# A change to a kernel

A Trainium2 kernel in Tile. Each change is traced through the code before it is run; then its result is given, and at the end why.

## The inputs

From the reference program:

~~~python
D_MODEL = 1024
BATCH = 1
SEQ = 1024
DEPTH = 1
DEC_BATCH = 8
DEC_SEQ = 4
PAST_LEN = 8192
PAGE_SIZE = 128
MLSTM_WIDTH = D_MODEL // 2
MLSTM_HEADS = 4
MLSTM_DH = MLSTM_WIDTH // MLSTM_HEADS
MLSTM_CHUNK = 64
SGU_WIDTH = D_MODEL // 4
SGU_HEADS = 4
SGU_DH = SGU_WIDTH // SGU_HEADS
SGU_CHUNK = 128
POOL_WIDTH = D_MODEL - MLSTM_WIDTH - SGU_WIDTH
POOL_WINDOWS = (2, 4, 8, 16)
POOL_GROUPS = len(POOL_WINDOWS)
POOL_DG = POOL_WIDTH // POOL_GROUPS
POOL_BUF = max(POOL_WINDOWS) - 1
PEER_HEADS = 8
PEER_NKEYS = 128
PEER_EXPERTS = PEER_NKEYS ** 2
PEER_TOPK = 16
PEER_DQ = 256
PEER_DK = PEER_DQ // 2
PEER_BLOCK = 128
ALPHA = (2 * DEPTH) ** 0.25
BETA = (8 * DEPTH) ** -0.25
LN_EPS = 1e-5
IN_COLS = 4 * MLSTM_WIDTH + 2 * MLSTM_HEADS + 2 * SGU_WIDTH + POOL_WIDTH
IN_SPLITS = [int(s) for s in np.cumsum([MLSTM_WIDTH] * 4 + [2 * MLSTM_HEADS] + [SGU_WIDTH] * 2 + [POOL_WIDTH])[:-1]]
kernel_name = 'hymba_mlstm_sgu_pool_peer_deepnorm_step'
~~~

The reference program's inputs, by name, type and shape:

~~~text
x_prompt: float32 [1, 1024, 1024]
x_sample: float32 [8, 4, 1024]
state_mlstm_C: float32 [1, 8, 4, 128, 128]
state_mlstm_n: float32 [1, 8, 4, 128]
state_mlstm_m: float32 [1, 8, 4]
state_pool: float32 [1, 8, 15, 256]
c_prompt: float32 [1, 1024]
c_sample: float32 [8, 1024]
w_ada: float32 [1, 1024, 6144]
b_ada: float32 [1, 6144]
w_in: float32 [1, 1024, 2824]
b_gate: float32 [1, 8]
mh_g: float32 [1, 512]
sgu_g: float32 [1, 256]
sgu_b: float32 [1, 256]
w_s: float32 [1, 4, 128, 128]
b_s: float32 [1, 4, 128]
w_pool: float32 [1, 4, 64, 64]
pool_scale: float32 [1, 256]
w_o: float32 [1, 1024, 1024]
ln1_g: float32 [1, 1024]
ln1_b: float32 [1, 1024]
w_pq: float32 [1, 1024, 2048]
peer_keys: float32 [1, 8, 2, 128, 128]
peer_u: float32 [1, 16384, 1024]
peer_v: float32 [1, 16384, 1024]
ln2_g: float32 [1, 1024]
ln2_b: float32 [1, 1024]
~~~

## The kernel

This version passes the check below. Parts that the changes do not touch are left out, as marked.

~~~python
from contextlib import ExitStack
import concourse.bass as bass
import concourse.tile as tile
from concourse import mybir
from concourse._compat import with_exitstack
F32 = mybir.dt.float32
F16 = mybir.dt.float16
BF16 = mybir.dt.bfloat16
I32 = mybir.dt.int32
U32 = mybir.dt.uint32
U16 = mybir.dt.uint16
AF = mybir.ActivationFunctionType
ALU = mybir.AluOpType
AX = mybir.AxisListType
P = 128
D = 1024
KD = D // P
NT = 8
NS = 32
NB = 8
H = 4
DH = 128
EPS = 1e-5
ALPHA = 2.0 ** 0.25
FAR = 1.0e4
LOW = -3.0e38
BUFS = {"ws": 3, "x": 2, "s": 6, "h": 8, "w": 3, "t": 4, D: 1, D // 2: 2}
LAG = 4
AHEAD = {}
AHEAD_U, AHEAD_V, AHEAD_F = 500, 500, 4000
PHASES = (
    (None, {"g_main": 1.0, "g_even": 0.7, "g_odd": 0.7, "g_mixed": 0.5, "g_routed": 0.5, "g_gather": 0.7}),
    (("routed", 0), {"g_main": 1.0, "g_even": 0.6, "g_odd": 0.6, "g_mixed": 0.6, "g_routed": 0.6, "g_gather": 0.5}),
    ("build", {"g_gates": 0.7, "g_even": 0.5, "g_odd": 0.5, "g_mixed": 0.5, "g_routed": 0.5, "g_gather": 0.7}),
    ("late", {"g_gather": 0.8}),
)
NROW = 7
MB = 2.78
GATHERED = (0, 1, 6, 7, NT)
DENSE = (2, 3, 4, 5)
PASSES = [0, 1], [2, 3, 4, 5, 6, 7, 8]
FRONT = [0, 1], [2, 3], [4, 5], [6]
BACK = [7, NT],
ND = len(DENSE) * P
TB = 32
BB = 16
NL = 6
GROUP = 4
SW, SU, SV, SG_, SC = 2.0 ** 8, 2.0 ** 8, 2.0 ** 6, 2.0 ** 12, 0.25
CANDS = [(j, 16 // (j + 1)) for j in range(16)]
NCAND = sum(n for _, n in CANDS)
def _cand_blocks():
    blocks, o, j = [], 0, 0
    while j < 16:
        w = 16 // (j + 1)
        n = 1
        while j + n < 16 and 16 // (j + n + 1) == w:
            n += 1
        blocks.append((j, n, w, o))
        o += n * w
        j += n
    return blocks
@with_exitstack
def kernel_body(ctx: ExitStack, tc: tile.TileContext, A, O):
    nc = tc.nc
    mm, tr = nc.tensor.matmul, nc.tensor.transpose
    V, S = nc.vector, nc.scalar
    small = ctx.enter_context(tc.tile_pool(name="small", bufs=1))
    dram = ctx.enter_context(tc.tile_pool(name="dram", bufs=1, space=bass.MemoryType.DRAM))
    psum = ctx.enter_context(tc.tile_pool(name="psum", bufs=1, space=bass.MemoryType.PSUM))
    class Scope:
        def __init__(self, name, side=None):
            self.cm = tc.tile_pool(name=name, bufs=1, side=side)
            self.pool = self.cm.__enter__()
        def close(self):
            self.cm.__exit__(None, None, None)
        def tile(self, name, shape, dtype=F32, bufs=1, tag=None):
            return self.pool.tile(list(shape), dtype, name=name, tag=tag or name, bufs=bufs)
    cur = {"front": Scope("front"), "proj": Scope("proj"), "rows": Scope("rows", "right")}
    def fin(name, n=D):
        if "fin" in cur:
            return cur["fin"].tile(name, (P, n), F32, BUFS[n], f"fin{n}")
        return xslab(name, (P, n)) if n == D else stream(name, (P, n))
    def run(*parts):
        busy = [0.0, 0.0, 0.0]
        parts = [[0.0, i, g, None] for i, g in enumerate(parts)]
        now = 0.0
        late = False
        while parts:
            if "late" in ready and not late:
                late = True
                now = max(busy)
                for x in parts:
                    x[0] = now
            p = min(x for x in parts if x[3] is None or x[3] in ready)
            if p[3] is not None:
                p[0], p[3] = max(p[0], now), None
            now = p[0]
            ahead = AHEAD.get(p[2].__name__, 0)
            tc.cur_priority -= ahead
            c = next(p[2], "end")
            tc.cur_priority += ahead
            if c == "end":
                parts.remove(p)
            elif c[0] == "wait":
                p[3] = c[1]
            else:
                end = now
                for e in range(3):
                    if c[e]:
                        busy[e] = max(busy[e], now) + c[e]
                        end = max(end, busy[e])
                p[0] += (end - now) * next(w for k, w in reversed(PHASES) if k is None or k in ready).get(p[2].__name__, 1.0)
    def xslab(name, shape=(P, D), dtype=F32):
        return cur["front"].tile(name, shape, dtype, BUFS["x"], "x")
    def slab(name, shape=(P, D), dtype=F32):
        return cur["front"].tile(name, shape, dtype, BUFS["s"], "s")
    def stream(name, shape=(P, D)):
        return cur["front"].tile(name, shape, F32, BUFS["ws"], "ws")
    def half(name, shape=(P, 528), dtype=F32):
        return cur["front"].tile(name, shape, dtype, BUFS["h"], "h")
    W = {}
    def bank(name, shape=(P, 512)):
        return psum.tile(list(shape), F32, name=name, tag="f", bufs=6)
    def keep(name, shape, dtype=F32, bufs=1):
        return small.tile(list(shape), dtype, name=name, tag=name, bufs=bufs)
    def work(name, shape, dtype=F32, bufs=1):
        return cur["front"].tile(name, shape, dtype, bufs)
    def load(name, src, dtype=F32, alloc=None):
        t = (alloc or work)(name, src.shape, dtype)
        nc.sync.dma_start(t, src)
        return t
    ada_d = dram.tile([9, 6 * D], F32, name="ada_d")
    ycat_d = dram.tile([NT + 1, P, KD, P], F32, name="ycat_d")
    G_d = dram.tile([ND // TB, P, P, TB], F32, name="G_d")
    qkvo_d = dram.tile([NT + 1, P, 4, 512], F32, name="qkvo_d")
    xd_d = dram.tile([len(DENSE), P, 2, KD, P], F16, name="xd_d")
    x1_d = dram.tile([NT + 1, P, D], F32, name="x1_d")
    x2_d = dram.tile([NT + 1, P, D], F32, name="x2_d")
    SH2, G1, SC2, G2 = 2048, 3072, 4096, 5120
    cT = half("cT", (P, KD, 32))
    nc.sync.dma_start(cT, A["cT"])
    ident = load("ident", A["ident"], alloc=keep)
    ce = half("ce", (P, KD, 32))
    S.activation(ce, cT, AF.Exp, scale=-1.0)
    V.tensor_scalar(ce, ce, 1.0, None, op0=ALU.add)
    V.reciprocal(ce, ce)
    V.tensor_mul(cT, cT, ce)
    adaT = work("adaT", [P, 4, 4, 9])
    GB = keep("GB", [P, 2, KD])
    held = {}
    def g_ada(bi):
        cols = [c0 + e for c0 in ((0, 1024), (3072, 2048), (4096, 5120))[bi] for e in (0, 512)]
        ps = bank("ps_ada")
        ab = held[bi] = stream("adab", (P, 512))
        for q in range(4):
            nc.sync.dma_start(ab[32 * q:32 * q + 32, :], A["b_ada"][0:1, cols[q]:cols[q] + 512].to_broadcast([32, 512]))
        if bi == 2:
            gb = stream("ln1", (P, 2, 512))
            for e, nm in enumerate(("ln1_g", "ln1_b")):
                for q in range(2):
                    nc.sync.dma_start(gb[32 * q:32 * q + 32, e, :], A[nm][0:1, q * 512:q * 512 + 512].to_broadcast([32, 512]))
        for k in range(KD):
            w = []
            for j in range(2):
                s = slab("wada")
                nc.sync.dma_start(s, A["w_ada"][k * P:(k + 1) * P, cols[2 * j]:cols[2 * j] + 1024])
                w.append(s)
            for q in range(4):
                mm(ps[32 * q:32 * q + 32, :], lhsT=cT[:, k, :], rhs=w[q // 2][:, (q % 2) * 512:(q % 2) * 512 + 512],
                   start=(k == 0), stop=(k == KD - 1), skip_group_check=True)
            yield 1.2, 0, 1.05 * MB
        V.tensor_add(ab, ps, ab)
        def by_channel(b):
            pt = bank("ps_adaT", (P, 4, P))
            for j in range(4):
                tr(pt[:, j, :], b[:, j * P:(j + 1) * P], ident)
            return pt
        if bi == 0:
            V.tensor_scalar(ab[64:128, :], ab[64:128, :], 1.0, None, op0=ALU.add)
            S.activation(adaT, by_channel(ab).rearrange("p j (q c) -> p j q c", q=4)[:, :, :, 0:9], AF.Copy)
        elif bi == 2:
            sc, sh = ab[0:64, :], held[1][0:64, :]
            V.tensor_scalar(sc, sc, 1.0, None, op0=ALU.add)
            V.tensor_mul(gb[0:64, 1, :], gb[0:64, 1, :], sc)
            V.tensor_add(sh, sh, gb[0:64, 1, :])
            V.tensor_mul(sc, sc, gb[0:64, 0, :])
            for e, b in enumerate((ab, held[1])):
                pt = by_channel(b)
                for q in range(2):
                    V.tensor_copy(GB[:, e, 4 * q:4 * q + 4], pt[:, :, 32 * q])
                for q in range(4):
                    c0 = (2 - e) * 2048 + q * 512
                    nc.sync.dma_start(ada_d[0:9, c0:c0 + 512], b[32 * q:32 * q + 9, :])
            held.clear()
        ready.add(("ada", bi))
        yield 0.6, 0.6, 0
    def load_block(c0, w=512, split=True):
        kk = 2048 // w
        r = [[], []] if split else [[]]
        for i in range(0, KD, kk):
            if not split:
                u = cur["proj"].tile("w", (P, kk, w), F32, BUFS["w"])
                nc.sync.dma_start(u, A["w_in"][i * P:(i + kk) * P, c0:c0 + w].rearrange("(k p) c -> p k c", p=P))
                r[0] += [u[:, k, :] for k in range(kk)]
                continue
            u = cur["proj"].tile("w", (P, 2, kk, w), F16, BUFS["w"])
            for j in range(0, kk, kk // 2):
                f = slab("wf", (P, kk // 2, w))
                k0 = (i + j) * P
                nc.sync.dma_start(f, A["w_in"][k0:k0 + kk // 2 * P, c0:c0 + w].rearrange("(k p) c -> p k c", p=P))
                h = u[:, 0, j:j + kk // 2, :]
                S.activation(h, f, AF.Copy, scale=SW)
                V.scalar_tensor_tensor(out=u[:, 1, j:j + kk // 2, :], in0=f, scalar=SW, in1=h, op0=ALU.mult, op1=ALU.subtract)
            for e in range(2):
                r[e] += [u[:, e, k, :] for k in range(kk)]
        return r
    def product(out, t, w, cs=None):
        n = NS if t == NT else P
        ps = ((0, 0),) if len(w) == 1 else ((0, 0), (0, 1), (1, 0))
        for i, (a, b) in enumerate(ps):
            for k in range(KD):
                x = X_[t][a][:, k, :n]
                y = w[b][k] if cs is None else w[b][k][:, cs]
                mm(out, lhsT=x if cs is None else y, rhs=y if cs is None else x, start=(i + k == 0),
                   stop=(i == len(ps) - 1 and k == KD - 1))
    C = {}
    def load_consts():
        W["g"] = load("w_g", A["w_g"])
        for nm in ("bgT", "cmask", "cmask_s", "id4", "mhgT", "mneg_s", "keep_s", "bmask_s"):
            C[nm] = load(nm, A[nm])
        ones = C["ones"] = work("ones4", [4, P])
        V.memset(ones, 1.0)
        o1 = C["ones1"] = work("ones1", [P, 1])
        V.memset(o1, 1.0)
        V.memset(Cst, 0.0)
    def load_mix_consts():
        mt = cur["proj"].tile
        C["band"] = load("band", A["band0"], alloc=mt)
        for nm in ("bandp", "band_s", "bandb_s", "psT", "wpool", "wsT", "wsT_s"):
            C[nm] = load(nm, A[nm], alloc=mt)
        for nm in ("sgu_g", "sgu_b"):
            C[nm] = mt(nm, [P, 256])
            nc.sync.dma_start(C[nm], A[nm].to_broadcast([P, 256]))
        for nm, n in (("wsT", P), ("wsT_s", NS)):
            nc.gpsimd.affine_select(out=C[nm], in_=C[nm], pattern=[[0, 4], [1, n]], compare_op=ALU.is_ge, fill=0.0,
                                    base=0, channel_multiplier=-1)
        for nm, n in (("bs", P), ("bs_s", NS)):
            b = C[nm] = mt(nm, [P, 2, n])
            for e in range(2):
                for c in range(2):
                    nc.sync.dma_start(b[64 * e:64 * e + 64, c, :], A[nm][2 * c + e:2 * c + e + 1, :].to_broadcast([64, n]))
    Cst = work("Cst", [P, H, 132])
    m_prev = {}
    pin = {}
    Y_ = {}
    top = {}
    ready = set()
    X_ = {}
    def modulated(t):
        n = NS if t == NT else P
        X = xslab("X", (P, KD, n))
        if t < NT:
            nc.sync.dma_start(X, A["xT"][t])
            for k in range(KD):
                S.activation(X[:, k, :], X[:, k, :], AF.Identity, scale=adaT[:, k % 4, 2 + k // 4, 0:1],
                             bias=adaT[:, k % 4, k // 4, 0:1])
        else:
            nc.sync.dma_start(X, A["xT_s"])
            for k in range(KD):
                x3 = X[:, k, :].rearrange("p (b i) -> p b i", b=NB)
                for a, op in ((1, ALU.mult), (0, ALU.add)):
                    V.tensor_tensor(out=x3, in0=x3,
                                    in1=adaT[:, k % 4, 2 * a + k // 4, 1:9].unsqueeze(2).to_broadcast([P, NB, 4]), op=op)
        pg = bank("pg", (P, 8))
        for k in range(KD):
            mm(pg[:n, :], lhsT=X[:, k, :n], rhs=W["g"][:, k, :], start=(k == 0), stop=(k == KD - 1))
        S.activation(gates[:n, t, :], pg[:n, :], AF.Copy)
        X_[t] = [X]
        if t not in PASSES[0]:
            d = cur["proj"].tile(f"X{t}", (P, 2, KD, n), F16)
            X_[t] = [d[:, 0], d[:, 1]]
            S.activation(d[:, 0], X, AF.Copy)
            V.tensor_sub(d[:, 1], X, d[:, 0])
    def rstd_of(mv, n, g, eps=EPS):
        v = mv[:n, :, 1]
        ve = keep("ve", [P, 4], bufs=2)[:n, :g]
        y = keep("vy", [P, 4], bufs=2)[:n, :g]
        y2 = keep("vy2", [P, 4], bufs=2)[:n, :g]
        V.tensor_scalar(ve, v, eps, None, op0=ALU.add)
        V.tensor_scalar(y.bitcast(I32), ve.bitcast(I32), 1, None, op0=ALU.arith_shift_right)
        V.tensor_scalar(y.bitcast(I32), y.bitcast(I32), -1.0, float(0x5F3759DF), op0=ALU.mult, op1=ALU.add)
        for i in range(4):
            V.tensor_mul(y2, y, y)
            V.tensor_mul(y2, y2, ve)
            V.tensor_scalar(y2, y2, -0.5, 1.5, op0=ALU.mult, op1=ALU.add)
            V.tensor_mul(v if i == 3 else y, y, y2)
    def heads(a):
        return a.rearrange("p (h c) -> p h c", h=H)
    def g_proj(t, j, w):
        n = NS if t == NT else P
        f = 1.0 if t in PASSES[0] else 1.0 / SW
        d = half("QKVO"[j]) if t == 0 else cur["proj"].tile("out", (P, 512), F32, 2)
        b = bank("pj")
        dh, bh = heads(d[:, 0:512]), heads(b)
        if j < 2:
            for h in range(H):
                product(bh[:, h, :n], t, w, slice(h * P, h * P + P))
            S.activation(dh[:, :, :n], bh[:, :, :n], AF.Copy, scale=f * DH ** -0.5 if j == 0 else f)
        else:
            product(b[:n], t, w)
            if j == 2 and t == 0:
                d4 = heads(d)
                V.memset(d4[:, :, 128:129], 1.0)
                S.activation(d4[:, :, 0:128], bh, AF.Copy)
            elif j == 2:
                S.activation(d[:n], b[:n], AF.Copy, scale=f)
            else:
                d3 = d[:n, 0:512]
                S.activation(d3, b[:n], AF.Exp, scale=-f)
                S.activation(d3, d3, AF.Ln, bias=1.0)
                S.activation(d3, d3, AF.Exp, scale=-1.0)
        if t == 0:
            held[j, "qkvo"] = d
# ... lines 325 to 332 left out
    def g_rec(t):
# ... lines 334 to 339 left out
        L = n // nb
        if t == 0:
            qT, kT, VT, SG = (held.pop((j, "qkvo")) for j in range(4))
            VT = heads(VT)
# ... lines 344 to 355 left out
        R = work("rows", [4, 6, P], bufs=1)
        ri, lf, rb, ra, rm, t0 = (R[:, i, :n] for i in range(6))
        RT = work("rowsT", [4, 4, P], bufs=1)
# ... lines 359 to 409 left out
        TT = work("TT", [P, 4, 4], bufs=2)
# ... lines 411 to 414 left out
        WP = half("WP", (P, H, P))
# ... lines 416 to 429 left out
        KW = half("KW", (P, 512))
# ... lines 431 to 433 left out
        HN = half("HN", (P, H, 132))
# ... lines 435 to 469 left out
        if t > 0:
            SG = half("SG")
            nc.sync.dma_start(SG[:n, 0:512], qkvo_d[t, :n, 3, :])
        SG = SG[:n, 0:512]
# ... lines 474 to 493 left out
        Y = y_tile(t, 0)
# ... lines 495 to 500 left out
    def y_tile(t, h):
        if t == 0:
            if t not in Y_:
                Y_[t] = slab("Y", (P, KD, P))
            return Y_[t][:, 4 * h:4 * h + 4, :]
        return half("YA", (P, 4, P)) if h == 0 else heads(cur["proj"].tile("out", (P, 512), F32, 2))
    def y_done(t, h, Y):
        n = NS if t == NT else P
        if t > 0:
            nc.sync.dma_start(ycat_d[t, :, 4 * h:4 * h + 4, :n], Y[:, :, :n])
        ready.add(("y", t, h))
    def g_mixers(t, wvp, wu):
# ... lines 513 to 521 left out
        VN = mt("VN", [P, 4, 64])
# ... lines 523 to 541 left out
        US = mt("US", [P, 2, P])
# ... lines 543 to 567 left out
        PL = mt("PL", [P, 2, P])
        S.activation(PL[:, :, :n], pp[:, :, :n], AF.Copy)
        yield 1.0, 0, 0
        Y = y_tile(t, 1)
# ... lines 572 to 579 left out
        py = bank("py", (P, 2, P))
# ... lines 581 to 587 left out
    def g_state_s(qT, KW, VT, TT, HN, dg):
# ... lines 589 to 597 left out
        for h in range(H):
            CT = xslab("CT_s", (P, NB, P))
# ... lines 600 to 638 left out
    def bc_row(name, col, t, alloc=slab, n=D):
        s = alloc(name)
        if t < NT:
            nc.sync.dma_start(s[:, 0:n], ada_d[0:1, col:col + n].to_broadcast([P, n]))
        else:
            for i in range(4):
                nc.sync.dma_start(s[i:NS:4, 0:n], ada_d[1:9, col:col + n])
        return s
    def par_row(name, c):
        s = fin(name, c.stop - c.start)
        nc.sync.dma_start(s, A[name][:, c].to_broadcast([P, c.stop - c.start]))
        return s
    blocks = _cand_blocks()
    rk = half("rank", (P, 2, 256))
# ... lines 653 to 657 left out
    def ln_rows(z, n):
        st = keep("st", [P, 4, 6], bufs=2)
        mv = keep("mv", [P, 4, 2], bufs=2)
        for e in range(2):
            V.bn_stats(st[:n, e, :], z[:n, e * 512:e * 512 + 512])
        V.bn_aggr(mv[:n, 0, :], st[:n, 0:2, :])
        rstd_of(mv[:, 0:1, :], n, 1)
        V.tensor_scalar(z[:n], z[:n], mv[:n, 0, 0:1], mv[:n, 0, 1:2], op0=ALU.subtract, op1=ALU.mult)
    def g_mix(ts):
        ns = {t: NS if t == NT else P for t in ts}
        py, z = {}, {}
# ... lines 669 to 690 left out
        for t in ts:
# ... lines 692 to 699 left out
            if t < NT:
                x2T = X2[t] = slab("x2T", (P, KD, P))
                for e in range(2):
                    pt = bank("pt", (P, 4, P))
                    for j in range(4):
                        k = 4 * e + j
                        tr(pt[:, j, :], z[t][:, k * P:(k + 1) * P], ident)
                        S.activation(x2T[:, k, :], pt[:, j, :], AF.Identity, scale=GB[:, 0, k:k + 1], bias=GB[:, 1, k:k + 1])
                yield 1.8, 0, 0
            if t in DENSE:
# ... lines 710 to 716 left out
            if t == NT:
                x2T = X2[t] = slab("x2T", (P, KD, P))
                for e in range(2):
                    pt = bank("pt", (P, 4, P))
                    for j in range(4):
                        k = 4 * e + j
                        tr(pt[:, j, :n], z[t][:n, k * P:(k + 1) * P], ident[:n, :n])
                    S.activation(x2T[:, 4 * e:4 * e + 4, :n], pt[:, :, :n], AF.Copy)
                yield 1.8, 0, 0
    def g_route(ts, early=False):
# ... lines 727 to 770 left out
    def g_choice(ts, early=False):
        for t in ts:
# ... lines 773 to 776 left out
            G = top[t][2][:, 1]
# ... lines 778 to 784 left out
    def g_select(t, n, h0, nh):
        TV, TI, rt = top[t]
        a0, a1 = 2 * h0, 2 * (h0 + nh)
        CA = work("CA", [P, 4, NCAND])[:n]
# ... lines 789 to 798 left out
        TF = work("TF", [P, 8, 16], F16)[:n]
        DI = work("DI", [P, 8, 16], F16)[:n]
# ... lines 801 to 803 left out
        PR = slab("PR", (P, 8, 16, 16), F16)[:n]
        S.activation(PR, DI.unsqueeze(3).to_broadcast([n, 8, 16, 16]), AF.Copy)
        yield 0, 1.7, 0
        PV = work("PV", [P, 4, 16])[:n]
        PI = work("PI", [P, 4, 16], U32)[:n]
# ... lines 809 to 816 left out
        IF, G = rt[:n, 0, h0:h0 + nh], rt[:n, 1, h0:h0 + nh]
        V.tensor_tensor(out=G, in0=PV, in1=PV[:, :, 0:1].to_broadcast([n, nh, 16]), op=ALU.subtract)
        PF = work("PF", [P, 2, 4, 16], F16)[:n]
        WK = slab("WK", (P, 2, 4, 16, 16), F16)[:n]
        GE, OF = WK[:, 0], WK[:, 1]
        steps = lambda e: rank[:n, e].unsqueeze(1).to_broadcast([n, nh, 16, 16])
        over = lambda a: a.unsqueeze(2).to_broadcast([n, nh, 16, 16])
        def total(X):
            for k in (8, 4, 2, 1):
                V.tensor_add(X[:, :, 0:k, :], X[:, :, 0:k, :], X[:, :, k:2 * k, :])
# ... lines 827 to 858 left out
    def g_x_split(i, t):
        x2T = X2[t]
        d = slab("xs", (P, 2, KD, P), F16)
        S.activation(d[:, 0], x2T, AF.Copy, scale=scale[:, 0:1])
        V.scalar_tensor_tensor(out=d[:, 1], in0=x2T, scalar=scale[:, 0:1], in1=d[:, 0], op0=ALU.mult, op1=ALU.subtract)
        nc.sync.dma_start(xd_d[i], d)
        yield 0, 1.2, 0.5 * MB
    def g_weights(i, t):
        sc = cur["build"]
        if "rep" not in C:
            C["rep"] = sc.tile("rep", [P, P, BB], F16)
            V.tensor_copy(C["rep"], iota16.unsqueeze(2).to_broadcast([P, P, BB]))
        IF, G = (top[t][2][:, e].rearrange("p h j -> p (h j)") for e in range(2))
        pt = bank("ptg", (P, 2, P))
        tr(pt[:, 0, :], IF, ident)
        tr(pt[:, 1, :], G, ident)
        ix = sc.tile("ix", [P, 2, P], I32)
        V.tensor_copy(ix[:, 0, :], pt[:, 0, :])
        V.tensor_scalar(ix[:, 1, :], ix[:, 0, :], P - 1, None, op0=ALU.bitwise_and)
        V.tensor_scalar(ix[:, 0, :], ix[:, 0, :], 7, None, op0=ALU.arith_shift_right)
        fx = sc.tile("fx", [P, 4, P], F16, 2)
        fl = sc.tile("fl", [P, P], F32, 2)
        V.tensor_copy(fx[:, 0:2, :], ix)
        V.tensor_scalar(fx[:, 2, :], pt[:, 1, :], SG_, None, op0=ALU.mult)
        V.scalar_tensor_tensor(out=fx[:, 3, :], in0=pt[:, 1, :], scalar=SG_, in1=fx[:, 2, :], op0=ALU.mult,
                               op1=ALU.subtract)
        V.tensor_copy(fl, fx[:, 3, :])
        yield 0.4, 1.0, 0
        for b in range(P // BB):
            ab = sc.tile("ab", [P, 3, P, BB], F16, 2)
            f = [fx[:, j, b * BB:b * BB + BB].unsqueeze(1).to_broadcast([P, P, BB]) for j in range(4)]
            eq = sc.tile("eq", [P, P, BB], F16)
            V.tensor_tensor(out=ab[:, 0], in0=C["rep"], in1=f[0], op=ALU.is_equal)
            V.tensor_tensor(out=eq, in0=C["rep"], in1=f[1], op=ALU.is_equal)
            V.tensor_tensor(out=ab[:, 1], in0=eq, in1=f[2], op=ALU.mult)
            V.tensor_tensor(out=ab[:, 2, :, NL:], in0=eq[:, :, NL:], in1=f[3][:, :, NL:], op=ALU.mult)
            for j in range(NL):
                S.activation(ab[:, 2, :, j], eq[:, :, j], AF.Copy, scale=fl[:, b * BB + j:b * BB + j + 1])
            if b * BB % TB == 0:
                gs = [sc.tile("gs", [P, 64, TB], F32, 3) for _ in range(2)]
            for t4 in range(0, BB, 4):
                pg = bank("pgm", (P, 4, P))
                for j in range(4):
                    for e in range(2):
                        mm(pg[:, j, :], lhsT=ab[:, 0, :, t4 + j], rhs=ab[:, 1 + e, :, t4 + j], start=(e == 0), stop=(e == 1))
                t0 = b * BB % TB + t4
                for e in range(2):
                    S.activation(gs[e][:, :, t0:t0 + 4].rearrange("p c t -> p t c"), pg[:, :, 64 * e:64 * e + 64], AF.Copy)
                yield 0.6, 1.1, 0.4 * MB
            if (b + 1) * BB % TB == 0:
                for e in range(2):
                    nc.sync.dma_start(G_d[i * (P // TB) + b * BB // TB, :, 64 * e:64 * e + 64, :], gs[e])
    def g_dense(sc):
        nch = P
        npair = GROUP // 2
        U, US, GL, PS, COEF, VR, VS, ACC, PO = ({} for _ in range(9))
        xd = sc.tile("xd", [P, len(DENSE), 2, KD, P], F16)
        nc.sync.dma_start(xd, xd_d.rearrange("i p a k t -> p i a k t"))
        for i in range(len(DENSE)):
            ACC[i] = sc.tile(f"acc{i}", [P, D])
        def ld_g(q):
            if q < nch // 4:
                w = GL[q] = sc.tile("g8", [P, ND // TB, 4, TB], F32, 2)
                nc.sync.dma_start(w, G_d[:, :, 4 * q:4 * q + 4, :].rearrange("b p c t -> p b c t"))
        def ld_u(n):
            if n < nch:
                U[n] = sc.tile("u", [P, KD, P], F32, 2)
                nc.sync.dma_start(U[n], A["peer_uT"][n])
        def sp_u(n):
            if n < nch:
                u = U.pop(n)
                us = US[n] = sc.tile("us", [P, 2, KD, P], F16, 2)
                S.activation(us[:, 0], u, AF.Copy, scale=SU)
                V.scalar_tensor_tensor(out=us[:, 1], in0=u, scalar=SU, in1=us[:, 0], op0=ALU.mult, op1=ALU.subtract)
        pv3 = A["peer_v"].rearrange("(a b) d -> a b d", b=P)
        def ld_v(x):
            if x < 2 * npair * (nch // GROUP):
                g, e, q = x // (2 * npair), x // npair % 2, x % npair
                VR[x] = sc.tile("v", [P, 2, 512], F32, 2)
                c0 = g * GROUP + 2 * q
                nc.sync.dma_start(VR[x], pv3[:, c0:c0 + 2, e * 512:e * 512 + 512])
        def sp_v(x):
            if x in VR:
                v = VR.pop(x)
                vs = VS[x] = sc.tile("vs", [P, 2, 2, 512], F16, 2 * npair)
                S.activation(vs[:, 0], v, AF.Copy, scale=SV)
                V.scalar_tensor_tensor(out=vs[:, 1], in0=v, scalar=SV, in1=vs[:, 0], op0=ALU.mult, op1=ALU.subtract)
        def mm_s(n):
            us = US.pop(n)
            ps = PS[n] = bank("psd", (P, len(DENSE), P))
            m = 0
            for a, b in ((0, 0), (0, 1), (1, 0)):
                for k in range(KD):
                    mm(ps, lhsT=us[:, a, k, :], rhs=xd[:, :, b, k, :], start=(m == 0), stop=(m == 23))
                    m += 1
        def coef(n):
            ps = PS.pop(n).rearrange("p i t -> p (i t)")
            t = sc.tile("act", [P, ND], F32, 2)
            S.activation(t, ps, AF.Gelu, scale=scale[:, 1:2])
            t3 = t.rearrange("p (b t) -> p b t", t=TB)
            V.scalar_tensor_tensor(out=t3, in0=t3, scalar=scale[:, 2:3], in1=GL[n // 4][:, :, n % 4, :], op0=ALU.mult,
                                   op1=ALU.mult)
            if n % 2 == 0:
                COEF[n // 2] = sc.tile("coef", [P, 2, 2, ND], F16, 2 * npair)
            d = COEF[n // 2][:, n % 2]
            S.activation(d[:, 0, :], t, AF.Copy)
            V.tensor_sub(d[:, 1, :], t, d[:, 0, :])
        def out(g, e, i):
            po = PO[g, e, i] = bank("po")
            m = 0
            for c in range(GROUP):
                d = COEF[(g * GROUP + c) // 2][:, c % 2]
                vs = VS[(2 * g + e) * npair + c // 2]
                for a, b in ((0, 0), (0, 1), (1, 0)):
                    mm(po, lhsT=d[:, a, i * P:(i + 1) * P], rhs=vs[:, b, c % 2, :], start=(m == 0), stop=(m == 3 * GROUP - 1))
                    m += 1
        def acc(g, e, i):
            po = PO.pop((g, e, i))
            a = ACC[i][:, e * 512:e * 512 + 512]
            if g == 0:
                V.tensor_scalar(a, po, scale[:, 3:4], None, op0=ALU.mult)
            else:
                V.scalar_tensor_tensor(out=a, in0=po, scalar=scale[:, 3:4], in1=a, op0=ALU.mult, op1=ALU.add)
        def ready_end():
            for i, t in enumerate(DENSE):
                E[i] = cur["fin"].tile(f"e{i}", (P, D))
                nc.sync.dma_start(E[i], x1_d[t])
                yield
            for i in range(len(DENSE)):
                alpha_x1(E[i], P)
                yield
        def end(i):
            z = ACC[i]
            V.tensor_mul(z, z, R["g2"])
            V.tensor_add(z, z, E[i])
            ln_rows(z, P)
            V.tensor_mul(z, z, R["ln2_g"])
            V.tensor_add(z, z, R["ln2_b"])
            nc.sync.dma_start(O["y_p"][DENSE[i] * P:(DENSE[i] + 1) * P, :], z)
        E = {}
        more = ready_end()
        ng = nch // GROUP
        ops = [("s", n) for n in range(GROUP)]
        for g in range(ng - 1):
            for e in range(2):
                for i in range(len(DENSE)):
                    ops.append(("o", g, e, i))
                    if i % 2:
                        ops.append(("s", (g + 1) * GROUP + 2 * e + i // 2))
        ops += [("o", ng - 1, e, i) for e, i in ((0, 0), (0, 1), (1, 0), (1, 1), (0, 2), (1, 2), (0, 3), (1, 3))]
        ld_g(0)
        ld_u(0)
        ld_u(1)
        sp_u(0)
        ld_v(0)
        ld_v(1)
        nv = 0
        last = None
        for j, op in enumerate(ops):
            if last:
                (coef if last[0] == "s" else acc)(*last[1:])
                if last[:3] == ("o", ng - 1, 1):
                    end(last[3])
            if op[0] == "s":
                n = op[1]
                ld_u(n + 2)
                if n % 4 == 1:
                    ld_g(n // 4 + 1)
                mm_s(n)
                sp_u(n + 1)
            else:
                out(*op[1:])
            if j >= len(ops) - 8 or (op[-1] % 2 and (op[0] == "o" or n < GROUP)):
                sp_v(nv)
                ld_v(nv + 2)
                nv += 1
            if j > len(ops) - 60 and j % 3 == 0:
                next(more, None)
            last = op
            yield (5.15, 1.77 + 2.2, 3.7) if op[0] == "s" else (2.58, 0.66, 0)
        acc(*last[1:])
        end(last[3])
        yield 0, 5, 0
    fold = load("fold", A["fold"], alloc=keep)
    it32 = half("iota128", (P, P))
    nc.sync.dma_start(it32, A["iota128"])
    iota16 = keep("iota16", [P, P], F16)
    V.tensor_copy(iota16, it32)
    delta = keep("delta", [P, 32, 32], BF16)
    nc.gpsimd.memset(delta, 0.0)
    nc.gpsimd.affine_select(out=delta, in_=delta, pattern=[[1, 32], [-1, 32]], compare_op=ALU.not_equal, fill=1.0, base=0,
                            channel_multiplier=0)
    coef = {}
    def gather(table, idx):
        s = cur["rows"].tile("row", (P, D), F32, NROW)
        nc.gpsimd.indirect_dma_start(out=s[:], out_offset=None, in_=A[table],
                                     in_offset=bass.IndirectOffsetOnAxis(ap=idx, axis=0))
        return s
    def u_items(t):
        smp = t == NT
        n = NS if smp else P
        IF, G = (top[t][2][:, e].rearrange("p h j -> p (h j)") for e in range(2))
        x2 = cur["rows"].tile("x2u", [P, D])
        ii = keep("ii", [P, P], I32, bufs=2)
        sv = keep("sv", [P, P], bufs=2)
        if smp:
            fr = keep("fr", [P, NS])
            for q in range(4):
                nc.sync.dma_start(x2[32 * q:32 * q + 32, :], x2_d[t, :NS, :])
                nc.sync.dma_start(fr[32 * q:32 * q + 32, :], IF[:NS, 32 * q:32 * q + 32])
            V.tensor_copy(ii[:, :NS], fr)
        else:
            nc.sync.dma_start(x2, x2_d[t])
        def step(k):
            if not smp and k % 16 == 0:
                V.tensor_copy(ii[:, k:k + 16], IF[:, k:k + 16])
            s = gather("peer_u", ii[:, k:k + 1])
            def use():
                V.tensor_tensor_reduce(out=s, in0=s, in1=x2, scale=1.0, scalar=0.0, op0=ALU.mult, op1=ALU.add,
                                       accum_out=sv[:, k:k + 1])
            return use
        for k in range(NS if smp else P):
            yield lambda k=k: step(k)
        def finish():
            if smp:
                s2 = keep("s2", [NS, P])
                for q in range(4):
                    nc.sync.dma_start(s2[:, 32 * q:32 * q + 32], sv[32 * q:32 * q + 32, :NS])
                a = s2
            else:
                a = sv
            S.activation(a[:n], a[:n], AF.Gelu)
            V.tensor_mul(a[:n], a[:n], G[:n])
            pt = bank("ptc", (P, 2, P))
            tr(pt[:, 0, :n], a[:n], ident[:n, :n])
            tr(pt[:, 1, :n], IF[:n], ident[:n, :n])
            cT_ = keep("cT_", [P, P], bufs=2)
            iT = keep("iT", [P, P], I32, bufs=2)
            V.tensor_copy(cT_[:, :n], pt[:, 0, :n])
            V.tensor_copy(iT[:, :n], pt[:, 1, :n])
            coef[t] = (cT_, iT)
        yield finish
    def v_items(t):
        smp = t == NT
        cT_, iT = coef[t]
        pv = [psum.tile([P, 512], F32, name=f"acc{e}", tag=f"acc{e}", bufs=1) for e in range(2)]
        nj = 8 if smp else 32
        hold = {}
        for j in range(nj):
            for q in range(4):
                def step(j=j, q=q):
                    if j % 2 == 0 and q == 0:
                        ce_ = hold["c"] = cur["rows"].tile("cexp", [P, 2, 4, 32], F32, 2)
                        if smp:
                            cv = cT_[:, 4 * j:4 * j + 8].rearrange("p (j q) -> p j q", q=4)
                            dv = delta[:, 4 * j:4 * j + 8, :].rearrange("p (j q) c -> p j q c", q=4)
                        else:
                            cv = cT_.rearrange("p (q j) -> p j q", q=4)[:, j:j + 2, :]
                            dv = delta[:, j:j + 2, :].unsqueeze(2).to_broadcast([P, 2, 4, 32])
                        V.tensor_tensor(out=ce_, in0=cv.unsqueeze(3).to_broadcast([P, 2, 4, 32]), in1=dv, op=ALU.mult)
                    tok = 4 * j + q if smp else 32 * q + j
                    s = gather("peer_v", iT[:, tok:tok + 1])
                    l = hold["c"][:, j % 2, q, :]
                    def use():
                        for e in range(2):
                            mm(pv[e][32 * q:32 * q + 32, :], lhsT=l, rhs=s[:, e * 512:e * 512 + 512], start=(j == 0),
                               stop=(j == nj - 1), skip_group_check=True)
                    return use
                yield step
        def finish():
            src = pv
            if smp:
                src = []
                if R:
                    f = cur["fin"].tile("zf", (P, D))
                    fs = [f[:, 0:512], f[:, 512:1024]]
                else:
                    fs = [fin("fsum", 512) for _ in range(2)]
                for e in range(2):
                    V.tensor_copy(fs[e], pv[e])
                yield 0, 1.2, 0
                for e in range(2):
                    b = bank("pfold")
                    mm(b[:NS], lhsT=fold, rhs=fs[e], start=True, stop=True)
                    src.append(b)
                yield 1.8, 0, 0
            if R:
                yield from g_finish(t, NS if smp else P, src)
            else:
                finish_tile(t, NS if smp else P, src)
        yield finish
    R = {}
    def load_rows():
        for nm in ("g2", "ln1_g", "ln1_b", "ln2_g", "ln2_b"):
            R[nm] = cur["fin"].tile("r_" + nm, (P, D))
            nc.sync.dma_start(R[nm], (ada_d[0:1, G2:G2 + D] if nm == "g2" else A[nm]).to_broadcast([P, D]))
    def alpha_x1(x, n):
        V.scalar_tensor_tensor(out=x[:n], in0=x[:n], scalar=ALPHA, in1=R["ln1_g"][:n], op0=ALU.mult, op1=ALU.mult)
        V.scalar_tensor_tensor(out=x[:n], in0=R["ln1_b"][:n], scalar=ALPHA, in1=x[:n], op0=ALU.mult, op1=ALU.add)
    ahead = {}
    def g_ahead(t):
        n = NS if t == NT else P
        x = cur["fin"].tile("x1f", (P, D))
        nc.sync.dma_start(x[:n], x1_d[t, :n, :])
        ahead[t] = x, bc_row("g2s", G2, t, lambda nm: cur["fin"].tile(nm, (P, D))) if t == NT else R["g2"]
        yield
        yield
        alpha_x1(x, n)
        yield
    def g_finish(t, n, src):
        x, g2 = ahead.pop(t)
        z = cur["fin"].tile("zf", (P, D))
        for e in range(2):
            c = slice(e * 512, e * 512 + 512)
            V.tensor_mul(z[:n, c], src[e][:n], g2[:n, c])
        yield 0, 1.2, 0
        V.tensor_add(z[:n], z[:n], x[:n])
        yield 0, 1.2, 0
        ln_rows(z, n)
        yield 0, 3, 0
        V.tensor_mul(z[:n], z[:n], R["ln2_g"][:n])
        yield 0, 1.2, 0
        V.tensor_add(z[:n], z[:n], R["ln2_b"][:n])
        nc.sync.dma_start(O["y_s"] if t == NT else O["y_p"][t * P:(t + 1) * P, :], z[:n])
        yield 0, 1.2, 1.5
    def finish_tile(t, n, src):
        z = bc_row("g2", G2, t, fin)
        for e in range(2):
            c = slice(e * 512, e * 512 + 512)
            V.tensor_mul(z[:n, c], src[e][:n], z[:n, c])
        for e in range(2):
            c = slice(e * 512, e * 512 + 512)
            x1 = fin("x1f", 512)
            nc.sync.dma_start(x1[:n], x1_d[t, :n, c])
            r = par_row("ln1_g", c)
            V.scalar_tensor_tensor(out=x1[:n], in0=x1[:n], scalar=ALPHA, in1=r[:n], op0=ALU.mult, op1=ALU.mult)
            V.tensor_add(z[:n, c], z[:n, c], x1[:n])
            r = par_row("ln1_b", c)
            V.scalar_tensor_tensor(out=z[:n, c], in0=r[:n], scalar=ALPHA, in1=z[:n, c], op0=ALU.mult, op1=ALU.add)
        ln_rows(z, n)
        for e in range(2):
            c = slice(e * 512, e * 512 + 512)
            r = par_row("ln2_g", c)
            V.tensor_mul(z[:n, c], z[:n, c], r[:n])
            r = par_row("ln2_b", c)
            V.tensor_add(z[:n, c], z[:n, c], r[:n])
        nc.sync.dma_start(O["y_s"] if t == NT else O["y_p"][t * P:(t + 1) * P, :], z[:n])
    def g_main():
        load_consts()
        load_mix_consts()
        yield from g_ada(0)
        for ts in PASSES:
            yield from g_first(ts)
        cur["proj"].close()
        cur["build"] = Scope("build")
        ready.add("build")
        for t in DENSE:
            yield from wait(("weights", t))
        yield from wait("chosen")
        for t in (NT - 1, NT):
            yield from wait(("y", t, 0))
        flush(0)
        cur["build"].close()
        cur["front"].close()
        cur["dense"] = Scope("dense")
        cur["fin"] = Scope("fin")
        cur["front"] = Scope("late")
        ready.add("late")
        BUFS["ws"] = 2
        BUFS["s"] = 5
        BUFS["t"] = 2
        dense = g_dense(cur["dense"])
        while "last" not in ready:
            yield next(dense)
        flush(0)
        cur["front"].close()
        cur["fin"].close()
        cur["fin"] = Scope("fin2")
        load_rows()
        with tc.manual_schedule():
            yield from dense
    def g_first(ts):
        split = ts is not PASSES[0]
        w = load_block(0, split=split)
        for j in range(4):
            wn = load_block(j * 512 + 512 if j < 3 else 2312, split=split)
            yield 0, 4.5 if split else 0, 2 * MB
            for t in ts:
                if j == 0:
                    modulated(t)
                    yield 0.5, 1.1, 0.5 * MB
                yield from g_proj(t, j, w)
            w = wn
        wu = load_block(2056, 256, split)
        yield 0, 0, MB
        for t in ts:
            yield from g_mixers(t, w, wu)
    def g_even():
        for t in range(0, NT + 1, 2):
            yield from g_rec(t)
    def g_odd():
        for t in range(1, NT, 2):
            yield from g_rec(t)
    def g_gates():
        yield from wait("build")
        for i, t in enumerate(DENSE):
            yield from wait(("routed", t))
            yield from g_weights(i, t)
            ready.add(("weights", t))
    def g_cond():
        yield from wait(("ada", 0))
        yield from g_ada(1)
        yield from g_ada(2)
        yield from g_scale()
    def g_mixed():
        yield from wait(("ada", 2))
        before = None
        for ts in FRONT:
            if before:
                yield from wait(("routing", before[0]))
            yield from g_mix(ts)
            ready.add(("mixed", ts[0]))
            before = ts
        yield from wait("late")
        for ts in BACK:
            yield from g_mix(ts)
            ready.add(("mixed", ts[0]))
            yield from wait(("routed", ts[-1]))
    def g_routed():
        for ts in FRONT + BACK:
            yield from wait(("mixed", ts[0]))
            ready.add(("routing", ts[0]))
            yield from g_route(ts, early=(ts[0] == 0))
    def g_chosen():
        for ts in list(FRONT) + list(BACK):
            yield from wait(("scored", ts[0]))
            yield from g_choice(ts, early=(ts[0] == 0))
            if ts == FRONT[-1]:
                ready.add("chosen")
        ready.add("last")
    pend = []
    def flush(n):
        while len(pend) > n:
            ahead, use = pend.pop(0)
            tc.cur_priority -= ahead
            use()
            tc.cur_priority += ahead
    def g_gather():
        todo = list(GATHERED)
        t = us = vs = None
        nu = nv = iu = iv = 0
        soon = iter(())
        done = []
        while todo or us or vs or done:
            if us is None and todo and (todo[0], 0) in ready and len(done) < 2:
                t = todo.pop(0)
                us, iu = list(u_items(t)), 0
                nu = len(us) - 1
            if vs is None and done:
                vs, iv = list(v_items(done[0])), 0
                nv = len(vs) - 1
            need = None
# ... lines 1321 to 1356 left out
def wait(key):
    yield "wait", key
_OUTS = {
# ... lines 1360 to 1363 left out
def _arrays(np, i):
# ... lines 1365 to 1393 left out
    a["bs"], a["bs_s"] = f(bs), f(np.tile(bs[:, :4], (1, NB)))
# ... lines 1395 to 1403 left out
    same = (s4 // 4) == (t4 // 4)
# ... lines 1405 to 1422 left out
    a["mneg_s"] = f(np.tile(np.where(first, LOW, 0.0), (4, 1)))
    a["keep_s"] = f(np.tile(np.where(first, 0.0, 1.0), (4, 1)))
# ... lines 1425 to 1428 left out
    a["delta"] = f(np.broadcast_to(np.eye(32)[None], (P, 32, 32)))
    return a
def kernel(**inputs):
    import numpy as np
# ... lines 1433 to 1436 left out
    A = {k: nc.dram_tensor(f"in_{k}", v.shape, F32, kind="ExternalInput").ap() for k, v in arrays.items()}
    O = {k: nc.dram_tensor(f"out_{k}", s, F32, kind="ExternalOutput").ap() for k, s in _OUTS.items()}
# ... lines 1439 to 1444 left out
    c = np.ascontiguousarray
    return (
        o["y_p"].reshape(1, 1024, D), o["y_s"].reshape(NB, 4, D),
        c(Cp[:, :, :128].transpose(1, 2, 0)).reshape(1, 1, 4, 128, 128), c(Cp[:, :, 128].T).reshape(1, 1, 4, 128),
# ... lines 1449 to 1453 left out
~~~

## The check

Each version is built for the chip and then run in the instruction-level simulator with its race detector on. The run must end, and the outputs must be finite and agree with the reference within bounds. A version can fail by a data race, a semaphore race, a deadlock, NaN or inf, wrong values, a read of memory that it has not written, or a refusal by the build. The simulator fills memory that was never written with NaN and refuses most reads of bytes that still belong to an earlier tile. Tile gives a tile its slot at its first write; tiles of one tag take their slots in the order in which the code first writes them, while other ready work may be reordered; a deadlock over slots is found when the kernel is built.

## Change 1, to the kernel above

~~~diff
--- before.py
+++ after.py
@@ -121,7 +121,7 @@
         return cur["front"].tile(name, shape, dtype, BUFS["h"], "h")
     W = {}
     def bank(name, shape=(P, 512)):
-        return psum.tile(list(shape), F32, name=name, tag="f", bufs=6)
+        return psum.tile(list(shape), F32, name=name, tag="f", bufs=5)
     def keep(name, shape, dtype=F32, bufs=1):
         return small.tile(list(shape), dtype, name=name, tag=name, bufs=bufs)
     def work(name, shape, dtype=F32, bufs=1):
@@ -1089,7 +1089,7 @@
                 a = sv
             S.activation(a[:n], a[:n], AF.Gelu)
             V.tensor_mul(a[:n], a[:n], G[:n])
-            pt = bank("ptc", (P, 2, P))
+            pt = psum.tile([P, 2, P], F32, name="ptc", tag="g", bufs=1)
             tr(pt[:, 0, :n], a[:n], ident[:n, :n])
             tr(pt[:, 1, :n], IF[:n], ident[:n, :n])
             cT_ = keep("cT_", [P, P], bufs=2)
~~~

### Trace

1. The diff, hunk by hunk.
 - Hunk 1, `bank`: tag "f" goes from `bufs=6` to `bufs=5`. Every `bank(...)` caller is touched, among them projections, ada, mixers, routing, `g_weights`, `g_dense`, `pfold`.
 - Hunk 2, `finish` inside `u_items`: `pt` leaves tag "f" and becomes `psum.tile([P, 2, P], F32, name="ptc", tag="g", bufs=1)`, a new tag with one slot. The two transposes into it and the two copies out of it keep their text.

2. PSUM space. The pool had 6 slots of "f" plus `acc0` and `acc1` at `bufs=1` each: 6 + 2 = 8 banks. Now it has 5 + 1 + 2 = 8. A "ptc" tile needs 2·128·4 = 1024 bytes and is padded to one 2 KiB bank. Eight banks of 2 KiB are what a partition has, so the sum fits exactly. Another psum tag could sit in an unseen line, but the old total of 8 already leaves no room for one.

3. Legality of the new tile. `tr(pt[:, 0, :n], a[:n], ident[:n, :n])` writes fp32 in PSUM from fp32 in SBUF, with n=128 or 32. `V.tensor_copy(cT_[:, :n], pt[:, 0, :n])` has one PSUM input, and so does the `iT` copy. The shape and dtype equal the earlier ones; the name `psum` is in the enclosing function and `v_items` uses it the same way. Every operand keeps its engine and memory.

4. Written before read? For t=0, both halves [0:128] are written by the transposes and then read. For t=NT, columns 0..31 of each half are written on 128 output partitions (a[:32] has 32 rows and 128 columns, giving [128, 32]), and `[:, :n]` is read with n=32. The read range equals the written range.

5. One slot for "g": can it jam? Order of tiles: the u finishes for t=0, 1, 6, 7, 8, five uses. Each `pt` has four accessors, all within one `finish` with no yield between them. Its last reader is the `iT` copy, which waits on the transposes and on the `iT` slot (`bufs=2`). That slot frees when the `gather("peer_v", iT[...])` of two tiles earlier are done. `len(done) < 2` limits new u work while two tiles await v. Does a v pass need "g"? Its steps use `acc0`/`acc1`, "row" and "cexp", and its smp finish uses `bank("pfold")`, tag "f". No "g" tile is held across a v pass, so the second "ptc" waits only for copies that can run.

6. Five slots for "f": which code holds several at once? `g_ada` holds `ps_ada` over eight yields, and two could not overlap since `g_cond` runs bi=1 then 2 after bi=0 is ready. `by_channel` takes one, then another after. `g_proj` takes one `pj`, `modulated` one `pg`, `g_weights` one `pgm` per group of four, with `ptg` dying before the loop. The smp finish holds two `pfold` banks across a yield and into `g_finish`.

7. Does a cycle arise? Under a rotation, a bank asked for would wait for the one five earlier to be released. The danger there would be a held bank whose release is written after five or more later banks. `ps_ada` is released by `V.tensor_add(ab, ps, ab)` after eight yields, during which other generators may allocate more than five banks. Under a rotation that would already have jammed with six slots; the page's "slots from free pool" says otherwise: a held bank removes one slot and the rest circulate. With five, one `ps_ada` leaves four.

8. Worst simultaneous holds. `g_mix(ts)` has `py` as a dictionary over ts, likely up to two tiles with two halves, four banks; those lines are left out and not guessed at. If four are held there, five slots leave one, which still circulates for single users; with `g_ada` excluded by `wait(("ada", 2))`. Mixers name `pp` and `py`, transient. `g_rec` and `g_state_s` lines are unseen too. A hold of two `pfold` for NT comes late: `finish` for NT runs when GATHERED ends, after all mixing of BACK, as NT is mixed in BACK itself.

9. `g_dense`: `psd` is consumed by `coef` on the next op, `po` by `acc` on the next; before that one more is written. Peak is two, plus two `pfold` during `manual_schedule`, four in all, and `ptc` is outside. Does `manual_schedule` pin order? The order written is one op later evacuated, so five slots suffice.

10. Bank conflicts. Two live tiles never share a bank, and reuse waits for the earlier tile's readers and writers, so the release edges cover the narrower rotation. `start=(k == 0)` with four quadrants per bank is untouched.

11. Weighing. Riskiest access: the second `ptc` transposing into the single "g" bank while the `iT` copy of the first may still read; Tile's release closes it, since the slot follows `V.tensor_copy(iT[:, :n], pt[:, 1, :n])`. The leftover doubt is the unseen holds of "f" in `g_mix` and `g_rec` across yields, which with one slot fewer could deadlock at build. The printed lines show no such cycle; the forecast is a pass, with deadlock the alternative.

Verdict before the run: it passes the check (chance of passing: 80 in 100).

### Result

The version passed the check.

## Why change 1 passed

A near version deadlocked:

~~~text
DeadlockException: Deadlock detected!
Tile v_19253 (needed by I-19254, InstDMACopy from kernel.py::939) is waiting for a slot of tag 'v' (without tag= or offset=, a tile's tag is its name) of pool 'dense' (bufs=2); all of that tag's slots are held by v_19048, v_19146.
Tile ptc_19203 (needed by I-19204, InstMatmult from kernel.py::1093) is waiting for a slot of tag 'acc0' of pool 'psum' (bufs=1); all of that tag's slots are held by acc0_14628.
[cut]
~~~

From that version to this one:

~~~diff
--- before.py
+++ after.py
@@ -122,5 +122,5 @@
     W = {}
     def bank(name, shape=(P, 512)):
-        return psum.tile(list(shape), F32, name=name, tag="f", bufs=6)
+        return psum.tile(list(shape), F32, name=name, tag="f", bufs=5)
     def keep(name, shape, dtype=F32, bufs=1):
         return small.tile(list(shape), dtype, name=name, tag=name, bufs=bufs)
@@ -1090,5 +1090,5 @@
             S.activation(a[:n], a[:n], AF.Gelu)
             V.tensor_mul(a[:n], a[:n], G[:n])
-            pt = psum.tile([P, 2, P], F32, name="ptc", tag="acc0", bufs=1)
+            pt = psum.tile([P, 2, P], F32, name="ptc", tag="g", bufs=1)
             tr(pt[:, 0, :n], a[:n], ident[:n, :n])
             tr(pt[:, 1, :n], IF[:n], ident[:n, :n])
~~~

The easiest place to break was the transpose tile in `finish` of `u_items`. It needs one PSUM bank while an earlier tile's v pass may still be open.

The near version put it on tag "acc0", `bufs=1`. The message says `ptc_19203` waits for that slot, held by `acc0_14628`. That tile is the accumulator from `v_items`: it is written by `start=(j == 0)` through `stop=(j == nj - 1)` and read only in the later `finish`. So the slot frees only after a whole v pass. Likely the rest of that pass stands behind the waiting transposes; the message is cut before it shows this edge. The 'v' entry is dense work stopped too, likely by the same block.

Here `tag="g", bufs=1` has, among the printed lines, only this user. Its last readers, the copies into `cT_` and `iT`, are in the same `finish` with no yield between, so no open accumulation can hold the slot. That rule comes from the code and the message.

The bank is paid for by `bufs=5` on "f": 5 + 1 + 2 = 8, the eight banks the Trainium skill's PSUM page gives. The pass shows that five "f" slots build and run. The chip: not run.

The trace in hindsight. The forecast was right. Step 5 decided it: "No "g" tile is held across a v pass". It lists `acc0`/`acc1` as what the v steps hold, which is the hold in the near version's message. Step 2's sum of 8 stands.

Step 9 is false in "before that one more is written" and "Peak is two". The loop calls `coef` or `acc` for `last` before `mm_s` or `out`, so in written order one dense bank is live; with two `pfold` that makes three, not "four in all".

Step 8 guessed at `g_mix`, and its holds and those of `g_rec` are left out; step 5 leaned on the partly printed `g_gather`. The result settles the doubt that five "f" slots might deadlock at build.

To carry over. When a short-lived PSUM tile is moved to another tag, check whether that tag's slot can be held by an accumulation that ends only after later-written work; a separate slot avoids the wait if the banks still add up to eight.
